# A change to a kernel

A Trainium2 kernel in raw Bass. Each change is traced through the code before it is run; then its result is given, and at the end why.

## The inputs

From the reference program:

~~~python
D_MODEL = 1024
BATCH = 1
SEQ = 256
DEPTH = 1
D_MIX = D_MODEL
D_MLSTM = D_MIX // 2
D_DIFF = D_MIX - D_MLSTM
ML_HEADS = 4
ML_HD = D_MLSTM // ML_HEADS
CONV_W = 4
CHUNK = 128
DA_HEADS = 4
DA_VD = D_DIFF // DA_HEADS
DA_QD = DA_VD // 2
Q_BLOCK = 128
REL_BUCKETS = 32
REL_MAX_DIST = 128
N_GROUPS = 4
EXP_PER_GROUP = 8
N_EXPERTS = N_GROUPS * EXP_PER_GROUP
TOP_K_FINE = 2
D_FF_EXP = 512
EPS = 1e-6
SUBLN_EPS = 1e-5
IN_COLS = 3 * D_MLSTM + 3 * D_DIFF
DEPTH_2 = 2
PLE_DIM = 256
D_FF = 2816
ROPE_THETA = 10000.0
RET_THETA = 10000.0
N_NORMS = 7
A_HEADS = 4
A_DK = 128
A_DV = 128
A_CHUNK = 64
B_Q_HEADS = 8
B_KV_HEADS = 2
B_HEAD_DIM = 64
B_WINDOW = 128
B_BLOCK = 128
C_HEADS = 4
C_DK = 256
C_DV = 512
C_CHUNK = 128
N_EVEN = (DEPTH_2 + 1) // 2
N_ODD = DEPTH_2 // 2
A_KW = A_HEADS * A_DK
A_VW = A_HEADS * A_DV
B_QW = B_Q_HEADS * B_HEAD_DIM
B_KW = B_KV_HEADS * B_HEAD_DIM
EVEN_IN = 2 * A_KW + 2 * A_VW + B_QW + 2 * B_KW
EVEN_OUT = A_VW + B_QW
C_KW = C_HEADS * C_DK
def setup_inputs(seed=0):
    out = dict(first_inputs(seed))
    for name, value in second_inputs(seed + 1).items():
        if name != "x":
            out[name + "_2"] = value
    return out
def setup_inputs(seed=0):
    import zlib
    import numpy as np
    out = dict(_drawn_inputs(seed))
    spreads = {}
    factors = {'b_rg': 3.401,
     'b_re': 3.521,
     'hgrn_lb_2': 6.872,
     'conv_b': 5.058,
     'm_norm_g': 3.312,
     'm_skip': 12.664,
     'da_norm_g': 2.976,
     'norm2_g': 2.815}
    for name, (base, spread) in spreads.items():
        noise = np.random.default_rng([zlib.crc32(name.encode()), seed]).standard_normal(out[name].shape)
        drawn = base * np.exp(spread * noise) if base else spread * noise
        out[name] = __import__('jax').numpy.asarray(drawn.astype(out[name].dtype))
    for name, factor in factors.items():
        out[name] = (out[name] * factor).astype(out[name].dtype)
    return out
~~~

## The kernel

This version passes the check below. Parts that the changes do not touch are left out, as marked.

~~~python
from contextlib import ExitStack
import numpy as np
import concourse.bass as bass
from concourse import mybir
ALU = mybir.AluOpType
ACT = mybir.ActivationFunctionType
F32 = mybir.dt.float32
F32R = mybir.dt.float32r
I32 = mybir.dt.int32
AX = mybir.AxisListType.X
P = 128
T = 256
NT = T // P
D = 1024
KC = D // P
UNIT = 2048
RING = 6
NH = 4
FF = 2816
FB = FF // 256
E = 32
CAP = 64
ROUNDS = T // CAP
BIG = 1.0e6
NEG = -1.0e30
EPS = 1e-6
SUBLN_EPS = 1e-5
LAM0 = 0.8 - 0.6
TWO_PI = 6.283185307179586
COLS = {}
def _table(entries):
    parts, at = [], 0
    for name, a in entries:
        a = np.asarray(a, np.float32)
        full = np.zeros((P, a.shape[1]), np.float32)
        full[:a.shape[0]] = a
        COLS[name] = (at, a.shape[1])
        at += a.shape[1]
        parts.append(full)
    return np.concatenate(parts, axis=1)
def _tables():
    i = np.arange(P)
    j = np.arange(2 * P)
    upto = (i[:, None] <= i[None, :]).astype(np.float32)
    always = _table([
        ("ident", np.eye(P)),
        ("mask3", np.concatenate([upto, np.ones((P, P)), upto], axis=1)),
# ... lines 48 to 53 stand in the diff
    large = 16 + (np.log(np.maximum(n, 1).astype(np.float32) / 16) / np.float32(np.log(8.0)) * 16).astype(np.int32)
    buckets = np.zeros((33, 384), np.float32)
    buckets[np.where(n < 16, n, np.minimum(large, 31)), m] = 1.0
    buckets[32, m] = m > T - 1
    first = _table([(f"sel{h}", (np.arange(NH)[:, None] == h) * np.ones((1, P))) for h in range(NH)]
                   + [("buckets", buckets), ("flip", np.eye(P)[::-1])])
    dist = i[:, None] + P - j[None, :]
    band = np.where((dist >= 0) & (dist < P), 0.0, NEG)
    rot = np.zeros((P, P), np.float32)
    for f in range(P):
        rot[f + 32 if f % 64 < 32 else f - 32, f] = -1.0 if f % 64 < 32 else 1.0
    dup = [(np.arange(P)[:, None] == 64 * g + i[None, :] % 64) for g in range(2)]
    second = _table([
        ("band3", np.concatenate([band[:, P:], band], axis=1)),
        ("rot", rot), ("dup0", dup[0]), ("dup1", dup[1]),
        ("duprot0", rot[:, i % 64]), ("duprot1", rot[:, 64 + i % 64]),
        ("freq_b", (10000.0 ** (-np.arange(0, 64, 2, dtype=np.float32) / np.float32(64)))[i % 32][:, None]),
        ("freq_c", (10000.0 ** (-np.linspace(0.0, 1.0, P, dtype=np.float32)))[:, None]),
    ])
    return always, first, second
def _decays():
    lg = np.log1p(-np.exp2(-5.0 - np.arange(NH, dtype=np.float32))).astype(np.float32)
    d = (np.arange(T)[None, :] - np.arange(P)[:, None]).astype(np.float32)
    out = np.where(d[None] >= 0, np.exp(np.maximum(d, 0.0)[None] * lg[:, None, None]), 0.0) / 16.0
# ... lines 78 to 84 stand in the diff
    scratch_dram = nc.dram_tensor("bias_rows", (NH, 384), F32, kind="Internal").ap()
    ctx = ExitStack()
    with ctx:
        def sb(name, shape, dt=F32):
            return ctx.enter_context(nc.sbuf_tensor(name, shape, dt))
        signals = {}
        def sig(name):
            if name not in signals:
                signals[name] = ctx.enter_context(nc.semaphore(name))
            return signals[name]
        ring_at = (nc.sbuf_base + 31) // 32 * 32
        raw = sb("raw", [P, RING, UNIT])
        wl = nc.alloc_sbuf_tensor_at("wl", [P, RING, UNIT], F32R, offset=ring_at)
        wh = sb("wh", [P, RING, UNIT], F32R)
        mring = nc.alloc_sbuf_tensor_at("mring", [P, 2 * RING + 4, UNIT], F32, offset=ring_at)
        aa = sb("aa", [P, 16, 2, T], F32R)
        ah, al = aa[:, :, 0, :], aa[:, :, 1, :]
        x = sb("x", [P, NT, D])
        arena_at = (nc.sbuf_base + 31) // 32 * 32
        arena = sb("arena", [P, 12288])
        scr = sb("scr", [P, 2048])
        cA = sb("cA", [P, ALWAYS.shape[1]])
        cB = sb("cB", [P, SECOND.shape[1]])
        gb = sb("gb", [P, D])
        vrow = gb[:, 0:256]
        vcol = sb("vcol", [P, 256])
        sm = sb("sm", [P, 176])
        nrounds_i = sb("nrounds_i", [1, 8], I32)
        acc = ctx.enter_context(nc.psum_tensor("acc", [P, 4, 512], F32))
        pw = ctx.enter_context(nc.psum_tensor("pw", [P, 4, 512], F32))
        def two(ap):
            return ap.rearrange("p (c t) -> p c t", c=2)
        def cst(name):
            c0, n = COLS[name]
            if name in ALWAYS_NAMES:
                return cA[:, c0:c0 + n]
            return cB[:, c0:c0 + n]
        ident = cst("ident")
        rd = ah[:, :, :].bitcast(F32)
        pF = arena[:, 0:5120]
        F_C, F_V, F_Z, F_Q, F_K = 0, 1024, 2048, 3072, 4096
        vd = arena[:, 5120:6144].rearrange("p (t n) -> p t n", t=NT)
        cact = arena[:, 6144:7168]
# ... lines 128 to 139 stand in the diff
        btile = gb[:, :].rearrange("p (h j) -> p h j", h=NH)
        gbias = sm[:, 0:2]
        lamq = sm[:, 2:6]
        relb = sm[:, 6:10]
        brow = arena[:, 11368:11752]
        gu = arena[:, 0:512]
        hid = arena[:, 512:1024].rearrange("p (e c s) -> p e c s", e=2, c=4)
        sel = arena[:, 1536:1792].rearrange("p (t e s) -> p t e s", t=NT, e=2)
        gate_now = arena[:, 1792:1796].rearrange("p (t e) -> p t e", t=NT)
        selT = nc.alloc_sbuf_tensor_at("selT", [P, T], F32R, offset=arena_at + 4 * 2048)
        y_hi = nc.alloc_sbuf_tensor_at("y_hi", [P, D], F32R, offset=arena_at + 4 * 6144)
        y_lo = nc.alloc_sbuf_tensor_at("y_lo", [P, D], F32R, offset=arena_at + 4 * 7168)
        slot_gate = sm[:, 56:57]
        gate_all = arena[:, 2560:2820].rearrange("p (t e) -> p t e", t=NT)
        pos_all = arena[:, 2820:3080].rearrange("p (t e) -> p t e", t=NT)
        wr = arena[:, 3080:3368].rearrange("p (c g) -> p c g", g=36)
        br = arena[:, 3368:3404]
        rt = arena[:, 3404:4096]
        h2 = arena[:, 4096:6144].rearrange("p (t k f) -> p t k f", t=NT, k=KC)
        h2T = arena[:, 6144:8192].rearrange("p (c t) -> p c t", c=KC)
        masks = rt[:, 264:328].rearrange("p (t e) -> p t e", t=NT)
        gate_tok, hid_rows = (scr[:, k:k + 512].rearrange("p (t n) -> p t n", t=NT) for k in (0, 1024))
        silu_s = arena[:, 8192:8448].rearrange("p (c s) -> p c s", c=4)
        held = (arena[:, 10240:12288], scr[:, :])
        xg = arena[:, 8704:9728].rearrange("p (k s) -> p k s", k=KC)
        zr = ctx.enter_context(nc.sbuf_tensor("zr", [P, P], F32R))
        sinks = sm[:, 160:168]
# ... lines 167 to 199 left out
        M_SLOT = [4, 5, 10, 11, 0, 6, 1, 7, 2, 8, 3, 9]
# ... lines 201 to 217 left out
            def more(self, name, n=1):
                self.seen[name] = self.seen.get(name, 0) + n
                self.eng.wait_ge(sig(name), self.seen[name])
# ... lines 221 to 236 left out
        def _(sp):
            w = Waits(sp)
            def load(ep, u, src, it=0, shape="p k n -> p (k n)"):
# ... lines 240 to 242 left out
                slot = u % RING
                k = src.shape[1]
                dst = raw[:, slot, :].rearrange("p (k n) -> p k n", k=k)
                sp.dma_start(dst[:, :, 0:src.shape[2]], src).then_inc(sig(f"{ep}_landed{slot}"), 16)
# ... lines 247 to 253 left out
            def expert_unit(n, x, dst_slot=None, landed="m_landed"):
                if n < 8:
                    wt = (a["w_eg"], a["w_eu"])[n % 2]
                    k0 = 4 * (n % 4 // 2)
                    src = wt[0, bass.ds(x, 1)].rearrange("o (p k) n -> p (o k) n", k=KC)[:, k0:k0 + 4, :]
                else:
                    k0 = 2 * ((n - 8) // 2)
                    src = a["w_ed"][0, bass.ds(x, 1)].rearrange("o (p k) n -> p (o k) n", k=4)[:, k0:k0 + 2, :]
                slot = M_SLOT[n] if dst_slot is None else dst_slot
                space = held[n] if dst_slot == "held" else mring[:, slot, :]
                dst = space.rearrange("p (k n) -> p k n", k=src.shape[1])
                sp.dma_start(dst, src).then_inc(sig(f"{landed}{n}"), 16)
# ... lines 266 to 341 left out
                        load("b", u + 2, w2v[:, bass.ds(it * 2 + par, 1)].rearrange("p o k n -> p (o k) n"), it)
                load("b", u0 + 32, rows_unit(w2, 20))
            for l in range(2):
                ffn(l, 1)
                if l == 0:
                    w1, w2 = a["even_w_in_2"][0], a["even_w_out_2"][0]
                else:
                    w1, w2 = a["odd_w_in_2"][0], a["odd_w_out_2"][0]
                for j in range(UB[(l, "mix_out")] - UB[(l, "mix_in")]):
                    load("b", UB[(l, "mix_in")] + j, cols_unit(w1, (ODD_ORDER if l else EVEN_ORDER)[j] * 256))
                for j in range(UB[(l, "ffn2")] - UB[(l, "mix_out")]):
                    load("b", UB[(l, "mix_out")] + j, rows_unit(w2, 2 * j if l else (2 * j + 4) % 8))
                ffn(l, 2)
                load("b", UB[(l, "ple_proj")], rows_unit(a["ple_w_proj_2"][l], 0))
                for j in range(4):
                    load("b", UB[(l, "ple_gate")] + j, rows_unit(a["ple_w_gate_2"][l], 2 * j))
            for t in range(NT):
                for half in range(2):
                    sp.wait_ge(sig("out_ready"), 2 * t + half + 1)
                    part = slice(half * 512, (half + 1) * 512)
                    sp.dma_start(out_v[:, t, part], x[:, t, part]).then_inc(sig("out_stored"), 16)
            sp.wait_ge(sig("out_stored"), 64)
        @block.gpsimd
        def _(pool):
            w = Waits(pool)
            def small(dst, src, name):
                pool.dma_start(dst, src, allow_slow_non_contiguous=True).then_inc(sig(name), 16)
# ... lines 369 to 374 stand in the diff
            small(vrow[112:120, 0:128], a["norm1_g"].rearrange("l (c p) -> (l c) p", p=P), "gain_rows")
            small(vrow[V_CW:V_CW + 16, 128:256], a["conv_w"].rearrange("l j (c p) -> (l j c) p", p=P), "rows")
            small(vrow[V_CB:V_CB + 4, 128:256], a["conv_b"].rearrange("l (c p) -> (l c) p", p=P), "rows")
            small(vrow[V_MG:V_MG + 4, 128:256], a["m_norm_g"].rearrange("l (c p) -> (l c) p", p=P), "rows")
            small(vrow[V_SK:V_SK + 4, 128:256], a["m_skip"].rearrange("l (c p) -> (l c) p", p=P), "rows")
            small(vrow[V_DA:V_DA + 1, 128:256], a["da_norm_g"], "rows")
            small(vrow[V_LB:V_LB + 8, 128:256], a["hgrn_lb_2"].rearrange("l (c p) -> (l c) p", p=P), "rows")
            small(vrow[V_HG:V_HG + 1, 128:256], a["hgrn_onorm_g_2"], "rows")
            small(vrow[V_RG:V_RG + 4, 128:256], a["ret_onorm_g_2"].rearrange("l (c p) -> (l c) p", p=P), "rows")
            pool.wait_ge(sig("a_landed1"), 16)
# ... lines 385 to 391 stand in the diff
            small(relb[0:32, :], a["rel_bias"], "relb")
            w.more("bias_rows")
            pool.dma_start(scratch_dram, brow[0:NH, :]).then_inc(sig("bias_stored"), 16)
            pool.wait_ge(sig("bias_stored"), 16)
            small(btile, bass.AP(scratch_dram.tensor, 0, [[1, P], [384, NH], [1, T]]), "btile")
            w.more("btile_used")
            gain(a["norm2_g"], 0)
            small(wr[:, :, 0:4], a["w_rg"][0].rearrange("(p c) g -> p c g", c=KC), "router")
            small(wr[:, :, 4:36], a["w_re"][0].rearrange("(p c) g j -> p c (g j)", c=KC), "router")
            small(br[:, 0:4], bass.AP(a["b_rg"].tensor, 0, [[0, P], [1, 4]]), "router")
            small(br[:, 4:36], bass.AP(a["b_re"].tensor, 0, [[0, P], [1, 32]]), "router")
            w.more("gain_free")
            gain(a["normf_g"], 0)
            small(cB[:, :], a["consts_second"], "consts")
            for l in range(2):
                w.more("gain_free")
                gain(a["norm_g_2"], (l * 7 + 1) * D)
                if l == 0:
                    pos_dst = arena[:, 7168:7424].bitcast(I32)
                else:
                    pos_dst = scr[:, 512:768].bitcast(I32)
                w.more("pos_space")
                small(pos_dst, bass.AP(a["positions_2"].tensor, 0, [[0, P], [1, T]]), "pos")
                if l == 0:
                    small(sinks, bass.AP(a["attn_sinks_2"].tensor, 0, [[0, P], [1, 8]]), "pos")
                else:
                    small(cB[:, 0:DECAYS.shape[1]], a["decays"], "pos")
# ... lines 419 to 428 left out
                small(arena[:, 2048:2560].rearrange("p (t n) -> p t n", t=NT),
# ... lines 430 to 433 left out
        def _(pe):
            w = Waits(pe)
            def mm(out, lhs, rhs, start=True, stop=True):
                return pe.matmul(out, lhs, rhs, start=start, stop=stop, skip_group_check=True)
# ... lines 438 to 530 left out
            for t in range(NT):
                w.more("xn_ready")
                for c in range(KC):
                    last = pe.transpose(turned_at(c, t * P, (t + 1) * P), xn[:, t, c * P:(c + 1) * P], ident)
                    if t == 0 and c == KC - 1:
                        w.more("gain_rows", 32)
                        pe.transpose(acc[:, 2, 0:P], vrow[:, 0:P], ident).then_inc(sig("gains_turned"), 1)
# ... lines 538 to 566 left out
            def turn_heads(src, dst):
                w.more("heads_normed")
                for h in range(NH):
                    for t in range(NT):
                        last = pe.transpose(dst[:, h // 2, (h % 2) * T + t * P:(h % 2) * T + (t + 1) * P],
                                            src[:, t, h, :], ident)
# ... lines 573 to 585 left out
            def diff_out(h):
                w.more("weights_ready")
                turned = acc[:, 0, :] if h < 3 else pw[:, 2, :]
                for t in range(3):
                    last = pe.transpose(turned[:, t * P:(t + 1) * P], dmix[:, t * P:(t + 1) * P], ident)
# ... lines 591 to 600 left out
                    q = pF[64 * c:64 * c + 64, F_Q + h * T:F_Q + (h + 1) * T]
                    k = pF[64 * c:64 * c + 64, F_K + h * T:F_K + (h + 1) * T]
                    mm(b[:, 0:P], q[:, 0:P], k[:, 0:P])
                    last = mm(b[:, P:P + T], q[:, P:T], k)
                last.then_inc(sig("pairs_ready"), 1)
            keep_clock(20, acc[:, 3, :])
            project(0)
            project(1)
            w.more("rows", 128)
            pe.transpose(acc[:, 0, 0:P], vrow[:, P:2 * P], ident).then_inc(sig("rows_turned"), 1)
            project(2)
            w.more("consts_first", 16)
            w.more("relb", 16)
            w.more("relb_neg")
            mm(acc[0:NH, 3, 0:384], relb[0:33, :], cst("buckets")[0:33, :]).then_inc(sig("psum_for_dve"), 1)
            project(3)
            w.more("mweights", 80)
            w.more("cact")
            w.more("bias_rows")
            for j in range(2):
                for h in range(NH):
                    last = mm(acc[:, 2 * j + h // 2, (h % 2) * T:(h % 2 + 1) * T], mqk[:, (j * NH + h) * P:(j * NH + h + 1) * P],
                              cact[:, h * T:(h + 1) * T])
            last.then_inc(sig("qk_psum"), 1)
            project(4)
            w.more("qm")
            w.more("km")
# ... lines 628 to 634 stand in the diff
            for t in range(NT):
                for h in range(NH):
                    last = pe.transpose(acc[:, 2 + t, h * P:(h + 1) * P],
# ... lines 638 to 644 stand in the diff
                last = mm(pw[:, 2 + half, :], cst("flip"), gb[:, half * 512:(half + 1) * 512])
            last.then_inc(sig("psum_for_act"), 1)
            project(6)
            w.more("gate_rows")
            for t in range(NT):
                pe.transpose(acc[:, 1, t * 4:t * 4 + 4], a_row[:, t * P:(t + 1) * P], ident[0:NH, 0:NH])
                pe.transpose(acc[:, 1, 8 + t * 4:12 + t * 4], nm_row[:, t * P:(t + 1) * P], ident[0:NH, 0:NH])
            w.more("vt1", 2)
            for h in range(NH):
                last = mm(acc[:, 2 + h // 2, (h % 2) * T:(h % 2 + 1) * T], cst(f"sel{h}")[0:NH, :], mx_row)
            last.then_inc(sig("psum_for_dve"), 1)
            evacuated(6)
            w.more("bias_ready")
            diff_logits(0)
            project(7)
            w.more("exponents_ready", 4)
            mlstm_scores(0)
            mlstm_scores(1)
            w.more("pairs_used")
            mlstm_scores(2)
            mlstm_scores(3)
            evacuated(7)
            diff_out(0)
            for h in range(NH):
                mlstm_values(h)
            project(8)
# ... lines 671 to 695 left out
            def turn_h2(t, half):
                w.more("h2_ready")
                for c in range(4 * half, 4 * half + 4):
                    last = pe.transpose(pw[:, 2 * t + half, (c % 4) * P:(c % 4 + 1) * P], h2[:, t, c, :], ident)
# ... lines 700 to 714 left out
            routed(1, 1).then_inc(sig("psum_for_dve"), 1)
            keep_clock(22, pw[:, 3, :])
            w.more("masks")
            ones = cst("mask3")[:, P:2 * P]
            mm(acc[:, 1, 0:32], cst("before"), masks[:, 0, :])
            mm(acc[:, 1, 32:64], cst("before"), masks[:, 1, :], True, False)
            mm(acc[:, 1, 32:64], ones, masks[:, 0, :], False, True)
            mm(acc[:, 1, 64:96], ones, masks[:, 0, :], True, False)
            mm(acc[:, 1, 64:96], ones, masks[:, 1, :], False, True).then_inc(sig("psum_for_dve"), 1)
# ... lines 724 to 754 left out
            def turn_gated(e):
                for c in range(4):
                    last = pe.transpose(pw[:, GU_BANK[e], c * P:(c + 1) * P], gu[:, c:512:4], ident)
                last.then_inc(sig("gu_turned"), 1)
            def down(twos, odd):
                for j in range(2):
                    for e in range(2):
                        down_landed(8 + 2 * j + e, twos, odd)
                    for cc in range(2):
                        c = 2 * j + cc
                        for half in range(2):
                            for e in range(2):
                                n = 8 + 2 * j + e
                                slot = M_SLOT[n] if odd else 2 * RING + n - 8
                                wt = mring[:, slot, cc * D + half * 512:cc * D + (half + 1) * 512]
# ... lines 770 to 779 left out
            def slots_turned(i):
                pe.wait_ge(sig("gate_now"), i + 1)
                pe.wait_ge(sig("sel_ready"), i + 1)
                for t in range(NT):
                    pe.transpose(pw[:, 3, t * P:(t + 1) * P], sel[:, t, :, :].rearrange("p e s -> p (e s)"), ident)
# ... lines 785 to 864 left out
            def ffn(l, n, idx):
# ... lines 866 to 876 left out
                def step(it, b, last=False):
# ... lines 878 to 882 left out
                    if by_tile:
                        w.more("dve_for_pe", 2)
                        for c in range(2):
                            for t in range(NT):
                                turned = pe.transpose(acc[:, 0, c * T + t * P:c * T + (t + 1) * P], hid_rows[:, t, c * P:(c + 1) * P], ident)
# ... lines 888 to 904 left out
                if n == 2:
                    w.more("p_loaded", 16)
                    pe.wait_ge(sig("ff_gate"), activations(idx, FB - 1))
                    for c in range(2):
                        for t in range(NT):
                            last = pe.transpose(pw[:, 0, c * T + t * P:c * T + (t + 1) * P], pt[:, t, c * P:(c + 1) * P], ident)
                    last.then_inc(sig("psum_for_act"), 1)
                last_rows("b", ((u0 + 31, 10), (u0 + 32, 8)), lambda i: pe.wait_ge(sig("ff_ready"), activations(idx, FB - 2 + i)))
            def ple(l):
# ... lines 914 to 923 left out
                def turn_plain(t):
                    for c in range(KC):
                        last = pe.transpose(plain_turned(t, c), x[:, t, c * P:(c + 1) * P], ident)
# ... lines 927 to 949 left out
            def even():
# ... lines 951 to 959 left out
                def rotated():
                    evacuated(3)
                    for c in range(4):
                        mm(acc[:, c // 2, (c % 2) * T:(c % 2 + 1) * T], cst("rot"), qb[:, c * T:(c + 1) * T])
                    for g in range(2):
                        mm(acc[:, 2, g * T:(g + 1) * T], cst(f"dup{g}"), kb)
                        last = mm(acc[:, 3, g * T:(g + 1) * T], cst(f"duprot{g}"), kb)
                    last.then_inc(sig("psum_for_dve"), 1)
# ... lines 968 to 978 left out
                def values(s):
                    for h in (2 * s, 2 * s + 1):
                        w.more("weights_ready")
                        for j in range(3):
                            last = pe.transpose(acc[:, h % 2, j * P:(j + 1) * P], swl[h % 2][:, j * P:(j + 1) * P], ident)
# ... lines 984 to 1053 left out
            def odd():
# ... lines 1055 to 1080 left out
                def turn_head(h):
# ... lines 1082 to 1084 left out
                    for cc in range(4):
                        for t in range(NT):
                            last = pe.transpose(pw[:, 2 + cc // 2, (cc % 2) * T + t * P:(cc % 2) * T + (t + 1) * P],
                                                oo[:, t * 4 + h, cc * P:(cc + 1) * P], ident)
# ... lines 1089 to 1148 left out
        def _(act):
# ... lines 1150 to 1160 left out
            def silu_table():
                act.activation(sm[:, 170:171], cst("tie")[:, 0:1], ACT.Silu)
            def sqrt_table():
                act.activation(sm[:, 171:172], cst("tie")[:, 0:1], ACT.Sqrt)
# ... lines 1165 to 1178 left out
            def evac_in(p):
                u = FIRST_ORDER[p]
                used("a", p)
                src = pw[:, p % 2, :]
                if u in (4, 5):
                    act.activation(pF[:, u * 512:(u + 1) * 512], src, ACT.Tanh, scale=0.5).then_inc(sig("proj_evac"), 1)
                elif u < 10:
                    act.activation(pF[:, u * 512:(u + 1) * 512], src, ACT.Copy).then_inc(sig("proj_evac"), 1)
                else:
                    act.activation(vd[:, :, (u - 10) * 256:(u - 9) * 256], src.rearrange("p (t n) -> p t n", t=NT),
                                   ACT.Copy).then_inc(sig("proj_evac"), 1)
            def num_copy(h):
                w.more("heads_ready")
                bank = (acc[:, 2, :], acc[:, 3, :], pw[:, 2, :], pw[:, 3, :])[h]
                src = bank[:, 0:258].rearrange("p (t d) -> p t d", t=NT)
                act.activation(sm[:, 32:40].rearrange("p (t h) -> p t h", t=NT)[:, :, h:h + 1], src[:, :, P:P + 1],
                               ACT.Copy).then_inc(sig("den_copied"), 1)
                w.more("den_copied")
                act.activation(ob[:, :, h, :], src[:, :, 0:P], ACT.Copy).then_inc(sig("heads_copied"), 1)
# ... lines 1198 to 1204 left out
                    act.activation(lo[:, c, P:P + T], lo[:, c, P:P + T], ACT.Exp, bias=sm[:, k + 2:k + 3],
                                   accum_out=sm[:, k + 10:k + 11]).then_inc(sig("exponentials"), 1)
            def diff_copies(h):
                w.more("weights_turned_psum")
                turned = acc[:, 0, :] if h < 3 else pw[:, 2, :]
                act.activation(dmixT, turned[:, 0:384], ACT.Copy).then_inc(sig("weights_turned"), 1)
                w.more("heads_ready")
                b = acc[:, 1, (h % 2) * T:(h % 2 + 1) * T] if h < 3 else pw[:, 3, 0:T]
                act.activation(ob2[:, :, h, :], b.rearrange("p (t d) -> p t d", t=NT), ACT.Copy).then_inc(sig("heads_copied"), 1)
            def gated_highs(heads):
                for h in heads:
                    w.more("head_gated")
                    act.activation(ah[:, 8 + h, :], arena[:, F_C + h * T:F_C + (h + 1) * T], ACT.Copy, scale=0.5).then_inc(sig("high"), 1)
            w.passed("first_tile")
            for p in range(1, 7):
                split("a", p)
                if p == 6:
                    w.more("qk_psum")
                    act.activation(qm.rearrange("p (b n) -> p b n", b=2), acc[:, 0:2, :], ACT.Copy).then_inc(sig("qm"), 1)
                if p >= 2:
                    evac_in(p - 2)
                if p == 3:
                    w.more("rows_turned")
                    act.activation(vcol[:, P:2 * P], acc[:, 0, 0:P], ACT.Copy).then_inc(sig("vcol"), 1)
                if p == 4:
                    w.more("dve_result")
# ... lines 1231 to 1237 stand in the diff
            act.activation(vt1[:, :, :, 0:P], acc[:, 2:4, :].rearrange("p t (h d) -> p t h d", h=NH), ACT.Copy).then_inc(sig("vt1"), 1)
            w.more("dve_result")
            act.activation(scr[0:NH, 1024:1280], scr[0:NH, 1280:1536], ACT.Exp, scale=-1.0).then_inc(sig("gate_exp"), 1)
            w.more("gate_exp")
            act.activation(scr[0:NH, 1280:1536], scr[0:NH, 1024:1280], ACT.Ln, bias=1.0).then_inc(sig("act_result"), 1)
            evac_in(5)
            w.more("psum_for_act")
            act.activation(gb[:, :].rearrange("p (b n) -> p b n", b=2), pw[:, 2:4, :], ACT.Copy).then_inc(sig("bias_ready"), 1)
            split("a", 8)
            evac_in(6)
            w.more("gate_cols")
            act.activation(sm[:, 24:32], sm[:, 24:32], ACT.Exp).then_inc(sig("floor"), 1)
            for h in range(NH):
                w.more("exponents_ready")
                act.activation(mw[h], mw[h], ACT.Exp, scale=-1.0).then_inc(sig("exponentials"), 1)
            diff_exps(0)
            split("a", 9)
            evac_in(7)
            diff_copies(0)
            for h in range(NH):
                num_copy(h)
            split("a", 10)
            evac_in(8)
            w.more("sum_ready")
            for g in range(2 * NH):
                act.activation(square_out[:, g, :], ob[:, g // NH, g % NH, :], ACT.Square, bias=sm[:, 40 + g:41 + g],
# ... lines 1264 to 1440 left out
            def gated_rms(u, col=None):
                for t in range(NT):
                    act.activation(sm[:, 158:159], cst("tie")[:, 0:1], ACT.Sigmoid)
# ... lines 1444 to 1489 left out
            def even():
# ... lines 1491 to 1494 left out
                def evac(p):
# ... lines 1496 to 1501 left out
                    src = pw[:, p % 2 if p > 1 else 2, :]
                    tt = src.rearrange("p (t n) -> p t n", t=NT)
                    if j in (4, 5):
                        ins = act.activation(ia[:, :, (j - 4) * 256:(j - 3) * 256], tt, ACT.Copy)
                    elif j == 10:
                        act.activation(kb, src[:, 0:T], ACT.Copy).then_inc(sig("kb"), 1)
                        w.more("kb")
                        ins = act.activation(vb, src[:, T:2 * T].rearrange("p (t n) -> p t n", t=NT), ACT.Copy)
                    else:
                        c0 = j * 512 if j < 4 else (j - 2) * 512
                        func = {0: ACT.Copy, 1: ACT.Sigmoid, 3: ACT.Silu, 4: ACT.Copy}[j // 2]
                        ins = act.activation(arena[:, c0:c0 + 512], src, func)
# ... lines 1514 to 1638 left out
        def _(dve):
# ... lines 1640 to 1672 left out
            dve.tensor_tensor_reduce(scr[:, D:2 * D], x[:, 0, :], x[:, 0, :], 1.0 / D, EPS,
                                     ALU.mult, ALU.add, sm[:, 10:11]).then_inc(sig("meansq_ready"), 1)
# ... lines 1675 to 1687 left out
            def bias_rows():
                w.more("psum_for_dve")
                dve.tensor_copy(brow[0:NH, :], acc[0:NH, 3, 0:384]).then_inc(sig("bias_rows"), 1)
            def convolution():
                w.more("proj_evac", 2)
                w.more("vcol")
                for s in range(4):
                    for c in range(4):
                        src, dst = pF[:, F_C + c * T:F_C + (c + 1) * T], cact[:, c * T:(c + 1) * T]
                        tap = small_col(V_CW + (3 - s) * 4 + c)
                        if s == 0:
                            ins = dve.tensor_scalar(dst, src, tap, small_col(V_CB + c), ALU.mult, ALU.add)
                        else:
                            ins = dve.scalar_tensor_tensor(dst[:, s:T], src[:, 0:T - s], tap, dst[:, s:T], ALU.mult, ALU.add)
                        ins.then_inc(sig("dve_step"), 1)
                    w.more("dve_step", 4)
                dve.sem_inc(sig("dve_result"), 1)
            def lam():
                then(dve.tensor_tensor(sm[:, 92:93], sm[:, 90:91], sm[:, 91:92], ALU.subtract))
                then(dve.tensor_scalar(sm[:, 92:93], sm[:, 92:93], LAM0, None, ALU.add))
                then(dve.tensor_scalar(sm[:, 93:94], small_col(V_DA), 1.0 - LAM0, None, ALU.mult))
                dve.sem_inc(sig("lam"), 1)
            def gate_rows():
                w.more("psum_for_dve")
                f, g_abs, g_ln, g_i = (scr[0:NH, k:k + T] for k in (768, 1280, 1280, 1536))
                ones_row = scr[0:NH, 1792:2048]
                dve.memset(ones_row, 1.0).then_inc(sig("dve_step"), 1)
                then(dve.tensor_scalar(f, acc[0:NH, 0, T:2 * T], gbias[0:NH, 1:2], None, ALU.add), n=2)
                then(dve.tensor_scalar(g_abs, f, -1.0, None, ALU.mult))
                dve.tensor_tensor(g_abs, f, g_abs, ALU.max).then_inc(sig("dve_result"), 1)
                dve.tensor_scalar(g_i, acc[0:NH, 0, 0:T], gbias[0:NH, 0:1], None, ALU.add).then_inc(sig("dve_step"), 1)
                then(dve.tensor_scalar(f, f, 0.0, None, ALU.min), n=2)
                w.more("act_result", 2)
                then(dve.tensor_tensor(f, f, g_ln, ALU.subtract))
                fsum = scr[0:NH, 1024:1280]
                then(dve.tensor_tensor_scan(fsum, ones_row, f, 0.0, ALU.mult, ALU.add))
                then(dve.tensor_tensor(a_row, g_i, fsum, ALU.subtract))
                then(dve.tensor_tensor_scan(mx_row, ones_row, a_row, 0.0, ALU.mult, ALU.max))
                then(dve.tensor_tensor(nm_row, fsum, mx_row, ALU.add))
                then(dve.tensor_scalar(nm_row, nm_row, -1.0, None, ALU.mult))
                dve.sem_inc(sig("gate_rows"), 1)
            for p in range(1, 4):
                split("a", p)
            convolution()
            w.more("mweights", 80)
            dve.tensor_tensor(sm[0:64, 88:90], lamq[0:64, 0:4:2], lamq[0:64, 1:4:2], ALU.mult).then_inc(sig("lam_prod"), 1)
            bias_rows()
            for p in range(4, 7):
                split("a", p)
            w.more("qk_psum")
            dve.tensor_copy(km.rearrange("p (b n) -> p b n", b=2), acc[:, 2:4, :]).then_inc(sig("km"), 1)
            dve.memset(vt1[:, :, :, P:P + 1], 1.0).then_inc(sig("vt1"), 1)
            split("a", 7)
            gate_rows()
            split("a", 8)
            lam()
            w.more("psum_for_dve")
            dve.tensor_copy(sm[:, 16:32], acc[:, 1, 0:16]).then_inc(sig("gate_cols"), 1)
            w.more("gate_cols")
            dve.wait_ge(sig("bias_stored"), 16)
# ... lines 1748 to 1750 left out
                dve.tensor_scalar(e[:, 0:T], mrow, sm[:, 16 + h:17 + h], 0.0, ALU.subtract, ALU.max).then_inc(sig("dve_step"), 1)
                then(dve.tensor_scalar(e[:, T:T + P], mrow[:, P:T], sm[:, 20 + h:21 + h], 0.0, ALU.subtract, ALU.max), n=2)
                dve.sem_inc(sig("exponents_ready"), 1)
            def diff_max(h):
# ... lines 1755 to 1758 left out
                for t, (c0, n) in enumerate(((0, P), (P, T))):
                    bias = btile[:, h, T - n:T].unsqueeze(1).broadcast_to([P, 2, n])
                    dve.scalar_tensor_tensor(lo[:, :, c0:c0 + n], b[:, :, c0:c0 + n], 64 ** -0.5, bias, ALU.mult, ALU.add).then_inc(sig("dve_step"), 1)
# ... lines 1762 to 1772 left out
                    dve.tensor_scalar(lo[:, 1, c0:c0 + n], lo[:, 1, c0:c0 + n], sm[:, 113 + 2 * t:114 + 2 * t], None, ALU.mult).then_inc(sig("dve_step"), 1)
# ... lines 1774 to 1782 left out
            for h in range(NH):
                w.more("exponentials")
                then(dve.tensor_tensor(mw[h], mw[h], cst("mask3"), ALU.mult))
# ... lines 1786 to 1792 left out
            for h in range(NH):
                dve.tensor_scalar(arena[:, F_C + h * T:F_C + (h + 1) * T], cact[:, h * T:(h + 1) * T], small_col(V_SK + h), None,
# ... lines 1795 to 1815 left out
            dve.tensor_scalar(sm[:, 64:72], sm[:, 64:72], 1.0 / P, EPS, ALU.mult, ALU.add).then_inc(sig("dve_result"), 1)
# ... lines 1817 to 1820 left out
            then(dve.tensor_tensor(obf, obf, bc(means), ALU.add))
# ... lines 1822 to 1826 left out
            def head_rstd(src, eps):
                sq = scr[:, 0:1024].rearrange("p (g d) -> p g d", g=8)
                then(dve.tensor_tensor(sq, src, src, ALU.mult))
                then(dve.reduce_sum(sm[:, 64:72], sq, AX))
                dve.tensor_scalar(sm[:, 64:72], sm[:, 64:72], 1.0 / P, eps, ALU.mult, ALU.add).then_inc(sig("dve_result"), 1)
                w.more("act_result")
                then(dve.reciprocal(sm[:, 80:88], sm[:, 72:80]))
                dve.tensor_tensor(src, src, bc(sm[:, 80:88]), ALU.mult).then_inc(sig("heads_normed"), 1)
            def y_of(h):
                return arena[:, F_C + h * T:F_C + (h + 1) * T]
            def gated(heads):
                for h in heads:
                    dve.scalar_tensor_tensor(y_of(h), pF[:, F_Z + h * T:F_Z + (h + 1) * T], 1.0, y_of(h), ALU.add,
# ... lines 1840 to 1846 left out
            for h in range(NH):
                src = acc[:, 2 + h // 2, (h % 2) * T:(h % 2 + 1) * T]
                dve.scalar_tensor_tensor(y_of(h), src, small_col(V_MG + h), y_of(h), ALU.mult, ALU.add).then_inc(sig("dve_step"), 1)
# ... lines 1850 to 1878 left out
            def sum_halves(t):
                w.more("squares", 2)
                dve.tensor_tensor(sm[:, 10 + t:11 + t], sm[:, 152 + 2 * t:153 + 2 * t], sm[:, 153 + 2 * t:154 + 2 * t],
                                  ALU.add).then_inc(sig("sum_ready"), 1)
# ... lines 1883 to 1886 left out
            for t in range(NT):
# ... lines 1888 to 1891 left out
                for h, xh in halves(t):
                    dve.tensor_tensor(xh, xh, acc[:, 2 * t + h, :], ALU.add).then_inc(sig("x_new"), 1)
# ... lines 1894 to 1903 left out
            w.more("psum_for_dve")
            w.more("router", 64)
            lr = rt[:, 0:72].rearrange("p (t n) -> p t n", t=NT)
            for t in range(NT):
                dve.tensor_tensor(lr[:, t, :], acc[:, 0, t * 36:(t + 1) * 36], br, ALU.add).then_inc(sig("dve_step"), 1)
# ... lines 1909 to 1913 left out
            def first_max(src, n, top, hot, tie):
                then(dve.tensor_reduce(top, src, AX, ALU.max))
                then(dve.tensor_tensor(hot, src, wide(top, n), ALU.is_equal))
                then(dve.tensor_tensor(hot, hot, tie.unsqueeze(1).broadcast_to([P, NT, n]), ALU.mult))
                then(dve.tensor_reduce(rt[:, 84:86], hot, AX, ALU.max))
                then(dve.tensor_tensor(hot, hot, wide(rt[:, 84:86], n), ALU.is_equal))
            tie4, tie8 = cst("tie")[:, 0:4], cst("tie")[:, 4:12]
# ... lines 1921 to 1935 left out
            then(dve.scalar_tensor_tensor(rest, hot1, NEG, sel8, ALU.mult, ALU.add))
# ... lines 1937 to 1946 left out
            then(dve.tensor_tensor(both, hot1, hot2, ALU.add))
# ... lines 1948 to 1952 left out
            then(dve.tensor_scalar(rt[:, 230:232], rt[:, 82:84], 1.0, None, ALU.add))
# ... lines 1954 to 1956 left out
            w.more("psum_for_dve")
            for t in range(NT):
                dve.scalar_tensor_tensor(pos_all[:, t, 0:32], masks[:, t, :], -BIG, acc[:, 1, t * 32:(t + 1) * 32], ALU.mult, ALU.add).then_inc(sig("dve_step"), 1)
            then(dve.tensor_reduce(rt[:, 256:257], acc[:, 1, 64:96], AX, ALU.max), n=3)
            dve.sem_inc(sig("positions_read"), 1)
            slots = cst("slot")[:, 0:CAP].unsqueeze(1).unsqueeze(1).broadcast_to([P, NT, 2, CAP])
# ... lines 1963 to 1968 left out
            then(dve.tensor_tensor(hot1, hot1, hot2, ALU.add))
            in_group(hot1, gate_all)
            for r in range(1, ROUNDS):
                dve.tensor_scalar(pos_all[:, :, r * 32:(r + 1) * 32], pos_all[:, :, 0:32], -float(r * CAP), None, ALU.add).then_inc(sig("dve_step"), 1)
                dve.tensor_copy(gate_all[:, :, r * 32:(r + 1) * 32], gate_all[:, :, 0:32]).then_inc(sig("dve_step"), 1)
                dve.tensor_scalar(rt[:, 256 + r:257 + r], rt[:, 256:257], r * CAP + 0.5, None, ALU.is_gt).then_inc(sig("dve_step"), 1)
# ... lines 1975 to 2004 left out
            def diagonal(t):
                sum_halves(t)
                rstd(t)
                dve.tensor_scalar(diag[:, t, :], ident, sm[:, 14 + t:15 + t], None, ALU.mult).then_inc(sig("diag_ready"), 1)
            for t in range(NT):
                dve.wait_ge(sig("scattered"), t + 1)
                for h, xh in halves(t):
                    dve.tensor_tensor(xh, xh, acc[:, 2 * t + h, :], ALU.add).then_inc(sig("x_new"), 1)
# ... lines 2013 to 2028 left out
            def normed_half(t, h):
                dve.scalar_tensor_tensor(x[:, t, h * 512:(h + 1) * 512], scr[:, t * D + h * 512:t * D + (h + 1) * 512],
                                         sm[:, 14 + t:15 + t], x[:, t, h * 512:(h + 1) * 512],
                                         ALU.mult, ALU.add).then_inc(sig("x_new"), 1)
            def add_normed(u, normed=True, col=None, spare=0):
                w.more("gain_loaded", 16)
                for t in range(NT):
# ... lines 2036 to 2042 left out
                    dve.tensor_tensor(scr[:, t * D:t * D + 512], acc[:, 2 * t, :], gb[:, 0:512], ALU.mult).then_inc(sig("dve_step"), 1)
# ... lines 2044 to 2050 left out
                    dve.tensor_tensor(sm[:, 10 + t:11 + t], sm[:, 152 + 2 * t:153 + 2 * t], sm[:, 153 + 2 * t:154 + 2 * t],
                                      ALU.add).then_inc(sig("sum_ready"), 1)
# ... lines 2053 to 2064 left out
                    if normed:
                        sum_halves(t)
                        rstd(t)
                        dve.tensor_scalar(diag[:, t, :], ident, sm[:, 14 + t:15 + t], None, ALU.mult).then_inc(sig("diag_ready"), 1)
# ... lines 2069 to 2084 left out
                        dve.tensor_tensor(scr[:, t * D + h * 512:t * D + (h + 1) * 512], sg[:, t, part], gb[:, part], ALU.mult).then_inc(sig("dve_step"), 1)
# ... lines 2086 to 2161 left out
            def trig_angles(l, freq):
# ... lines 2163 to 2168 left out
                then(dve.tensor_scalar(k, ang, 1.0 / TWO_PI, magic, ALU.mult, ALU.add))
                then(dve.tensor_scalar(k, k, magic, None, ALU.subtract))
                c1 = 6.28125
                c2 = float(np.round((TWO_PI - c1) * 2 ** 20) / 2 ** 20)
                for c in (c1, c2, TWO_PI - c1 - c2):
                    then(dve.scalar_tensor_tensor(ang, k, -c, ang, ALU.mult, ALU.add))
                then(dve.tensor_scalar(ang, ang, 3.1415925, -3.1415925, ALU.min, ALU.max))
                dve.sem_inc(sig("dve_result"), 1)
            def trig_cosines(l):
# ... lines 2178 to 2180 left out
                then(dve.tensor_scalar(cos, cos, -2.0, 1.0, ALU.mult, ALU.add))
            def even():
# ... lines 2183 to 2188 left out
                trig_angles(0, cst("freq_b"))
# ... lines 2190 to 2192 left out
                then(dve.tensor_scalar(sm[:, 128:132], sm[:, 124:128], -1.0, 1.0, ALU.mult, ALU.add))
                b16 = bsum.rearrange("p (g c) -> p g c", c=64)
                kd16 = kd.rearrange("p (g c) -> p g c", c=64)
                def log_sums():
                    w.more("act_result")
                    dve.tensor_scalar(fk, fk, -1.0, 1.0, ALU.mult, ALU.add).then_inc(sig("dve_step"), 1)
                    for g in range(16):
                        dve.tensor_tensor_scan(bsum[:, g * 64:(g + 1) * 64], cst("mask3")[:, P:P + 64], kd[:, g * 64:(g + 1) * 64],
                                               0.0, ALU.mult, ALU.add).then_inc(sig("dve_step"), 1)
# ... lines 2202 to 2207 left out
                    dve.tensor_tensor(qs, qs, eb, ALU.mult).then_inc(sig("dve_step"), 1)
                    dve.tensor_tensor(ks, ks, fk, ALU.mult).then_inc(sig("dve_step"), 1)
                    dve.tensor_tensor(kd, kd, fk, ALU.mult).then_inc(sig("dve_step"), 1)
# ... lines 2211 to 2216 left out
                    dve.tensor_tensor(far[2], kd4[:, :, 1, :], by(2), ALU.mult).then_inc(sig("dve_step"), 1)
                    dve.tensor_tensor(far[0], kd4[:, :, 0, :], by(1), ALU.mult).then_inc(sig("dve_step"), 1)
# ... lines 2219 to 2226 left out
                def roped():
                    w.more("psum_for_dve")
                    q_psum = acc[:, 0:2, :].rearrange("p b (c t) -> p (b c) t", c=2)
                    tmp = scr[:, 0:1024]
                    dve.tensor_tensor(v4(tmp, 4), q_psum, over(sin, 4), ALU.mult).then_inc(sig("dve_step"), 1)
                    dve.tensor_tensor(v4(qr, 4), v4(qb, 4), over(cos, 4), ALU.mult).then_inc(sig("dve_step"), 1)
                    dve.tensor_tensor(v4(kr, 2), v4(acc[:, 2, :], 2), over(cos, 2), ALU.mult).then_inc(sig("dve_step"), 1)
                    dve.tensor_tensor(v4(scr[:, 1024:1536], 2), v4(acc[:, 3, :], 2), over(sin, 2), ALU.mult).then_inc(sig("dve_step"), 1)
                    w.more("dve_step", 4)
                    dve.tensor_tensor(qr, qr, tmp, ALU.add).then_inc(sig("dve_step"), 1)
                    dve.tensor_tensor(kr, kr, scr[:, 1024:1536], ALU.add).then_inc(sig("dve_step"), 1)
                    w.more("dve_step", 2)
                    dve.sem_inc(sig("roped"), 1)
                def forget():
                    w.more("proj_evac", 5)
                    for h in range(NH):
                        f = fk[:, h * T:(h + 1) * T]
                        dve.tensor_scalar(f, f, sm[:, 128 + h:129 + h], sm[:, 124 + h:125 + h], ALU.mult, ALU.add).then_inc(sig("dve_step"), 1)
                    w.more("dve_step", 4)
                    dve.sem_inc(sig("dve_result"), 1)
                def soft(s):
                    for h in (2 * s, 2 * s + 1):
# ... lines 2249 to 2253 left out
                        then(dve.scalar_tensor_tensor(lo, pw[:, 2 + h % 2, 0:384], 64 ** -0.5, cst("band3"), ALU.mult, ALU.add))
# ... lines 2255 to 2259 left out
                def weighed(s):
                    for h in (2 * s, 2 * s + 1):
                        k = 96 + 8 * (h % 2)
                        w.more("exponentials", 3)
                        then(dve.tensor_tensor(sm[:, k + 2:k + 4], sm[:, k + 2:k + 4], sm[:, k + 4:k + 6], ALU.add))
# ... lines 2265 to 2267 left out
                            dve.tensor_scalar(e, e, sm[:, k + 6 + t:k + 7 + t], None, ALU.mult).then_inc(sig("dve_step"), 1)
# ... lines 2269 to 2292 left out
                def masked(h):
# ... lines 2294 to 2296 left out
                    then(dve.tensor_tensor(swl[h % 2], pw[:, 2 + h % 2, 0:384], cst("mask3"), ALU.mult))
# ... lines 2298 to 2323 left out
            def odd():
# ... lines 2325 to 2327 left out
                def turn(c):
                    x1, x2 = (arena[:, (2 * c + k) * T:(2 * c + k + 1) * T] for k in range(2))
                    t1, t2 = scr[:, 512:768], scr[:, 768:1024]
                    dve.tensor_tensor(t1, x2, sin, ALU.mult).then_inc(sig("dve_step"), 1)
                    dve.tensor_tensor(t2, x1, sin, ALU.mult).then_inc(sig("dve_step"), 1)
                    w.more("dve_step", 2)
                    dve.tensor_tensor(x1, x1, cos, ALU.mult).then_inc(sig("dve_step"), 1)
                    dve.tensor_tensor(x2, x2, cos, ALU.mult).then_inc(sig("dve_step"), 1)
                    w.more("dve_step", 2)
                    dve.tensor_tensor(x1, x1, t1, ALU.subtract).then_inc(sig("dve_step"), 1)
                    dve.tensor_tensor(x2, x2, t2, ALU.add).then_inc(sig("dve_step"), 1)
# ... lines 2339 to 2345 left out
                    dve.tensor_tensor(wt[:, 0:T], acc[:, h % 2, 0:T], dec, ALU.mult).then_inc(sig("dve_step"), 1)
                    dve.tensor_tensor(wt[:, T:T + P], acc[:, h % 2, T:T + P], dec[:, 0:P], ALU.mult).then_inc(sig("dve_step"), 1)
# ... lines 2348 to 2366 left out
                for j in range(3, 24):
# ... lines 2368 to 2370 left out
                    if j == 6:
                        trig_angles(1, cst("freq_c"))
# ... lines 2373 to 2398 left out
INPUTS = ["x", "w_in", "conv_w", "conv_b", "w_mq", "w_mk", "w_mgate", "b_mgate", "m_norm_g", "m_skip", "lambda_qk",
# ... lines 2400 to 2403 left out
def kernel(**inputs):
# ... lines 2405 to 2410 left out
    for name, value in given.items():
        v = np.ascontiguousarray(value)
# ... lines 2413 to 2417 left out
~~~

## The check

Each version is built for the chip and then run in the instruction-level simulator with its race detector on. The run must end, and the outputs must be finite and agree with the reference within bounds. A version can fail by a data race, a semaphore race, a deadlock, NaN or inf, wrong values, a read of memory that it has not written, or a refusal by the build. The simulator fills memory that was never written with NaN and refuses most reads of bytes that still belong to an earlier tile. The race detector takes semaphore waits and drains, with what follows from them, as order. Queue order serves between TensorE's matmuls and transposes, except in the row-tile case below; on another engine it does not order a compute instruction's write after an earlier compute instruction's read, whatever the distance. It also counts as data races, when nothing orders them, two engines on one PSUM bank and 32-partition quadrant, reads included; two matmuls from different row tiles of one tiling mode into one bank and quadrant; and two Pool instructions in which different Q7 cores both read or both write the same 16 partitions, the cores being counted from each operand's start partition. A wait on an engine's compute instruction covers its earlier compute instructions. Most reads of SBUF or PSUM bytes last written under another tensor's name are refused, padding included.

## Change 1, to the kernel above

~~~diff
--- before.py
+++ after.py
@@ -48,6 +48,7 @@
         ("before", (i[:, None] < i[None, :])),
         ("slot", np.tile(np.arange(CAP) - BIG, 2)[None, :] * np.ones((P, 1))),
         ("tie", np.concatenate([4 - np.arange(4), 8 - np.arange(8)])[None, :] * np.ones((P, 1))),
+        ("gate_sum", (i[:, None] % 32 == np.arange(8)[None, :])),
     ])
     m = np.arange(2 * T - 1 - P)
     n = np.maximum(T - 1 - m, 0)
@@ -78,7 +79,7 @@
     return np.ascontiguousarray(out.transpose(1, 0, 2).reshape(P, NH * T).astype(np.float32))
 ALWAYS, FIRST, SECOND = _tables()
 DECAYS = _decays()
-ALWAYS_NAMES = ("ident", "mask3", "before", "slot", "tie")
+ALWAYS_NAMES = ("ident", "mask3", "before", "slot", "tie", "gate_sum")
 def two_block_kernel(nc, a, out):
     x_in = a["x"].rearrange("b (t p) d -> p (b t) d", p=P)
     out_v = out.rearrange("b (t p) d -> p (b t) d", p=P)
@@ -128,12 +129,12 @@
         mqk = arena[:, 7168:8192]
         qm, km = arena[:, 8192:9216], arena[:, 9216:10240]
         vt1 = arena[:, 10240:11272].rearrange("p (t h d) -> p t h d", t=NT, h=NH)
-        wg = arena[:, 11272:11368].rearrange("p (c g) -> p c g", g=8)
+        wg = sb("wg", [P, 12, 32])
         a_row, nm_row, mx_row = (scr[0:NH, k * T:(k + 1) * T] for k in range(3))
         mw = [arena[:, k:k + 384] for k in (7168, 7552, 11368, 11752)]
         ob = arena[:, F_V:F_V + 1024].rearrange("p (t h d) -> p t h d", t=NT, h=NH)
         ob2 = arena[:, 9216:10240].rearrange("p (t h d) -> p t h d", t=NT, h=NH)
-        both_gates = arena[0:2 * NH, F_C:F_C + T]
+        gate_parts = arena[:, F_C:F_C + T]
         square_out = arena[:, 7168:8192].rearrange("p (g d) -> p g d", g=8)
         dlog = [a_.rearrange("p (c j) -> p c j", c=2) for a_ in (scr[:, 0:768], arena[:, 8192:8960])]
         dmix, dmixT = scr[:, 768:1152], scr[:, 1152:1536]
@@ -369,6 +370,7 @@
             def gain(vec, offset):
                 small(gb[:, :], bass.AP(vec.tensor, offset, [[0, P], [1, D]]), "gain_loaded")
             pool.memset(vrow, 0.0).then_inc(sig("rows_zero"), 1)
+            pool.memset(wg[:, :, :], 0.0).then_inc(sig("wg_zero"), 1)
             w.more("rows_zero")
             small(cA[:, :], a["consts_always"], "consts")
             small(vrow[0:112, 0:128], a["norm_g_2"].rearrange("l n (c p) -> (l n c) p", p=P), "gain_rows")
@@ -385,7 +387,8 @@
             small(cB[:, 0:FIRST.shape[1]], a["consts_first"], "consts_first")
             small(mqk[:, 0:512].rearrange("p (h n) -> p h n", h=NH), a["w_mq"][0].rearrange("h p n -> p h n"), "mweights")
             small(mqk[:, 512:1024].rearrange("p (h n) -> p h n", h=NH), a["w_mk"][0].rearrange("h p n -> p h n"), "mweights")
-            small(wg, a["w_mgate"][0].rearrange("(c p) g -> p c g", p=P), "mweights")
+            w.more("wg_zero")
+            small(wg[:, :, 0:2 * NH], a["w_mgate"][0].rearrange("(c p) g -> p c g", p=P), "mweights")
             small(gbias[0:NH, :], bass.AP(a["b_mgate"].tensor, 0, [[1, NH], [NH, 2]]), "mweights")
             small(lamq[0:64, :], bass.AP(a["lambda_qk"].tensor, 0, [[1, 64], [64, 4]]), "mweights")
             pool.memset(relb[32:33, :], NEG).then_inc(sig("relb_neg"), 1)
@@ -628,7 +631,7 @@
             evacuated(4)
             for c in range(12):
                 src = (qm, km, pF[:, F_V:F_V + 1024])[c // 4][:, (c % 4) * T:(c % 4 + 1) * T]
-                last = mm(acc[0:2 * NH, 0, 0:T], wg[:, c, :], src, c == 0, c == 11)
+                last = mm(acc[32 * (c % 4):32 * (c % 4 + 1), 0, 0:T], wg[:, c, :], src, c < 4, c >= 8)
             last.then_inc(sig("psum_for_act"), 1)
             w.more("lam_prod")
             mm(acc[:, 1, 16:18], cst("mask3")[0:64, P:2 * P], sm[0:64, 88:90]).then_inc(sig("psum_for_act"), 1)
@@ -638,7 +641,8 @@
                                         pF[:, F_V + h * T + t * P:F_V + h * T + (t + 1) * P], ident)
             last.then_inc(sig("psum_for_act"), 1)
             w.more("gates_copied")
-            mm(acc[0:NH, 0, T:2 * T], ident[0:2 * NH, NH:2 * NH], both_gates).then_inc(sig("psum_for_dve"), 1)
+            mm(acc[0:NH, 0, T:2 * T], cst("gate_sum")[:, NH:2 * NH], gate_parts)
+            mm(acc[0:NH, 0, 0:T], cst("gate_sum")[:, 0:NH], gate_parts).then_inc(sig("psum_for_dve"), 1)
             project(5)
             w.more("btile", 16)
             for half in range(2):
@@ -1231,7 +1235,7 @@
                     act.activation(cact, cact, ACT.Silu).then_inc(sig("cact"), 1)
             split("a", 7)
             w.more("psum_for_act")
-            act.activation(both_gates, acc[0:2 * NH, 0, 0:T], ACT.Copy).then_inc(sig("gates_copied"), 1)
+            act.activation(gate_parts, acc[:, 0, 0:T], ACT.Copy).then_inc(sig("gates_copied"), 1)
             w.more("psum_for_act")
             act.activation(sm[:, 90:92], acc[:, 1, 16:18], ACT.Exp).then_inc(sig("act_result"), 1)
             w.more("psum_for_act")
~~~

### Trace

1. The hunks, in order.
- Table: `gate_sum` joins ALWAYS, [128, 8], 1.0 where `i % 32 == g`. `cA` grows by 8 columns.
- `ALWAYS_NAMES` gains `gate_sum`, so `cst` reads it from `cA`.
- `wg` leaves `arena[:, 11272:11368]` and becomes its own tensor [128, 12, 32].
- `both_gates` (8 partitions) becomes `gate_parts = arena[:, 0:256]` on 128 partitions.
- Pool: memset of `wg`, new semaphore `wg_zero`.
- Pool: waits `wg_zero`, then DMA into `wg[:, :, 0:8]` on `mweights`.
- PE: twelve gate matmuls write `acc[32*(c%4):32*(c%4+1), 0, 0:256]`, start `c < 4`, stop `c >= 8`.
- PE: two summing matmuls into `acc[0:4, 0, 256:512]` and `acc[0:4, 0, 0:256]`. `psum_for_dve` moves to the second.
- ACT: copies `acc[:, 0, 0:256]` into `gate_parts`.

2. Table. `gate_sum` is appended last, so the older column offsets stay. The DMA `small(cA[:, :], a["consts_always"], "consts")` covers the new width. The host lines that supply `consts_always` and PE's wait on `consts` are left out. PE has used `ident` from the same DMA long before the new read.

3. Space. `wg` is 12·32·4 = 1536 bytes per partition and `cA` adds 32. Is there room? In bytes: `raw` 49152, `wh` 49152, `aa` 32768, `x` 8192, `arena` 49152, `scr` 8192, sum 196608. `cA` is 128+384+128+128+12+8 = 788 columns, 3152. `cB` is 384+5·128+2 = 1026 columns, 4104. `gb` 4096, `vcol` 1024, `sm` 704, `nrounds_i` 32, `zr` 512, `wg` 1536. The total is 196608 + 15160 = 211768. The Trainium skill, "SBUF — State Buffer", gives about 208 KiB usable, about 212,800 bytes. That leaves about 1,000 bytes, more than alignment of some fifteen tensors to 32 bytes takes. Lines 167 to 199 are left out and any allocation there is not counted. On the printed lines it fits.

4. Aliases. `mring` spans 16·8192 = 131072 bytes from `ring_at`, exactly `raw`, `wh` and `aa`. `selT`, `y_hi` and `y_lo` lie inside `arena`. `wg` is allocated after `nrounds_i`, outside all of them, so no other name writes its bytes.

5. Writes to `wg`. The memset covers all 384 columns. `w.more("wg_zero")` waits for 1 before the DMA issues, so the DMA lands after the zeros. The DMA count on `mweights` is unchanged: `mqk` twice, `wg`, `gbias`, `lamq`, 5·16 = 80, matching `w.more("mweights", 80)` on PE. PE thereby also follows the memset, through the Pool's wait. Columns 8:32 of every chunk are written zeros when read.

6. Pool neighbours. `pool.memset(vrow, 0.0)` and the new memset run back to back with no wait. Do different Q7 cores write the same 16 partitions? Both operands start at partition 0 and span 128, so core k writes partitions 16k to 16k+15 in both, and the bytes are in different tensors. The later `pool.memset(relb[32:33, :], NEG)` starts at partition 32 and so counts as core 0 on partitions that core 2 wrote in `wg`. It now issues after `w.more("wg_zero")`, which orders it behind the new memset. That wait closes the question.

7. The gate loop by hand.
- c=0: partitions 0:32, `qm` head 0, start.
- c=1: 32:64, start. c=3: 96:128, start.
- c=4: 0:32, `km` head 0, accumulates. c=7: 96:128, accumulates.
- c=8: 0:32, V head 0, stop. c=11: 96:128, stop.

Shapes are lhs [128, 32], rhs [128, 256], out [32, 256]. Does a later start clear an earlier group's bits? The Trainium skill, "PSUM — Partial Sum Buffer", states that a first matmul clears the bank only on the quadrants it writes, and that groups in different quadrants of one bank are independent. Each quadrant gets one start, at its first matmul, so c=4 finds the bits from c=0 set and adds. All twelve contract over rows 0:128, one row tile, so only column tiles differ, which that page allows on one bank. The Trainium skill, "TensorE: Matmul & The Clock Gate", places column tiles at 0, 32, 64 and 96 and measures 4×4 packing, while warning in its XBUS note that quadrant 3 is unsupported for one bus. The output at partition 96 is thus a possible build refusal, against a stated legal position.

8. PSUM order before the loop. Bank 0 is now written on all quadrants. The previous reader is ACT's `qm` copy of `acc[:, 0:2, :]` on all partitions, and PE has `w.more("qm")` above the loop. The increment on the last matmul covers the earlier ones.

9. The ACT copy. It reads partitions 0:128, columns 0:256, all written by the loop. PE meanwhile writes banks 1, 2 and 3, then stops at `w.more("gates_copied")`. Is `arena[:, 0:256]` free? It held projection unit `F_C`, read by DVE's `convolution` on all partitions. ACT waits `dve_result` at p == 4 before the Silu, and the convolution's `sem_inc` follows `w.more("dve_step", 4)`. ACT's own `evac_in` writes there precede it through `proj_evac`. The region is free on every partition.

10. The summing matmuls. Row 32q+g holds quadrant q's partial for gate g. `gate_sum[:, 4:8]` sums rows g, 32+g, 64+g, 96+g for g = 4..7. The rows with `i % 32 >= 8` are finite zeros times 0. The total is the sum over all 12 chunks, as before. The first writes forget gates to columns 256:512. The second starts again, clears bits and not data in quadrant 0, and overwrites columns 0:256 on partitions 0:4 with input gates. Nothing accumulates afterwards, so the forget values survive. DVE reads `acc[0:NH, 0, T:2 * T]` and `acc[0:NH, 0, 0:T]` after `psum_for_dve`, now on the second matmul, count unchanged. The overwrite of 0:256 follows ACT's read through `gates_copied`.

11. Later writers of `gate_parts`. DVE's `m_skip` product writes `arena[:, F_C + h*T ...]` after `gate_rows` consumed `psum_for_dve`, which follows both PE reads. The freed arena columns 11272:11368 have no printed reader. Bank 0 is next written by `diff_out(0)`, behind `w.more("gate_rows")`.

12. Weighing. No fault is certain on the printed lines. Two are possible, both at build: space, with about 1,000 bytes spare on the visible sum, and the fp32 output at partition 96. The riskiest new access is the interleaved accumulation in bank 0, closed by `c < 4` giving one start per quadrant, with the read of the padded columns closed by `w.more("wg_zero")`. The version is expected to pass.

Verdict before the run: it passes the check (chance of passing: 77 in 100).

### Result

The version passed the check. It also gave the right result on a Trainium2 chip.

## Why change 1 passed

A near version failed with a data race:

~~~text
PsumBankConflict: PSUM bank conflict (core 0): PE WRITE(acc) and the earlier Activation READ(acc) both use PSUM bank 1, partitions 0-31, and nothing orders them: the earlier instruction is Activation instruction #31 and engine PE is only synchronized with Activation instructions through #30.
Prior Instruction I-8073 : ACT Activation wait:S[psum_for_act]>=2 out=[dt.float32@sm_set+90:[[176, 128], [1, 2]]] in=[dt.float32@acc_set+528:[[2048, 128], [1, 2]], 0, 1, 0] func=ActivationFunctionType.Exp  update:S[act_result]++1
[cut]
~~~

From that version to this one:

~~~diff
--- before.py
+++ after.py
@@ -643,5 +643,5 @@
             w.more("gates_copied")
             mm(acc[0:NH, 0, T:2 * T], cst("gate_sum")[:, NH:2 * NH], gate_parts)
-            mm(acc[0:NH, 1, T:2 * T], cst("gate_sum")[:, 0:NH], gate_parts).then_inc(sig("psum_for_dve"), 1)
+            mm(acc[0:NH, 0, 0:T], cst("gate_sum")[:, 0:NH], gate_parts).then_inc(sig("psum_for_dve"), 1)
             project(5)
             w.more("btile", 16)
@@ -1720,5 +1720,5 @@
                 then(dve.tensor_scalar(g_abs, f, -1.0, None, ALU.mult))
                 dve.tensor_tensor(g_abs, f, g_abs, ALU.max).then_inc(sig("dve_result"), 1)
-                dve.tensor_scalar(g_i, acc[0:NH, 1, T:2 * T], gbias[0:NH, 0:1], None, ALU.add).then_inc(sig("dve_step"), 1)
+                dve.tensor_scalar(g_i, acc[0:NH, 0, 0:T], gbias[0:NH, 0:1], None, ALU.add).then_inc(sig("dve_step"), 1)
                 then(dve.tensor_scalar(f, f, 0.0, None, ALU.min), n=2)
                 w.more("act_result", 2)
~~~

The tight spot is the bank of the second summing matmul. PE's last wait on ScalarE before it is `w.more("gates_copied")`, raised by the copy of `acc[:, 0, 0:T]`. ScalarE's next instruction, the Exp of `acc[:, 1, 16:18]`, is not covered. `mm(acc[0:NH, 0, 0:T], ...)` stays in bank 0, whose last ScalarE reader is that copy.

The deciding rule comes from the check and from the Trainium skill, "PSUM — Partial Sum Buffer": two engines may not touch one bank and quadrant unordered, even at disjoint columns. The message agrees with it.

The near version wrote `acc[0:NH, 1, T:2 * T]`. The message names the Exp, I-8073, reading `acc_set+528` (512 + 16, bank 1), as Activation #31, with PE synchronized only through #30, likely the gate copy. The message as shown does not name the PE writer, but that matmul is the only PE line that differs from the passing version, so it is the writer. The near version's DVE read of bank 1 also precedes `w.more("act_result", 2)`, a likely second conflict (not run). In the passing version PE's next printed bank 1 writes follow `w.more("gate_rows")`, which DVE raises after that wait.

The second start clears bits, not data, so the forget gates in columns 256:512 survive, and `c < 4` gives each quadrant one start.

The trace in hindsight. The forecast was right. Step 10 decided it: "The overwrite of 0:256 follows ACT's read through `gates_copied`", with step 7's one start per quadrant. The sums of 788 and 1026 columns and 211768 bytes recount correctly.

The build and the chip run settle both open doubts, space and the output at partition 96. Step 10 did not note that the wait leaves ScalarE's Exp on bank 1 uncovered.

Steps 2 and 3 rested on left-out lines and said so. Step 11's "Bank 0 is next written by `diff_out(0)`" also did, without saying so: the banks of `diff_logits(0)` and `mlstm_scores` are not printed.

To carry over. When a change adds a matmul into PSUM, list the other engines' earlier accesses to that bank and quadrant, disjoint columns included, and check that PE's waits before the matmul cover each of them: by a wait on a compute instruction or an explicit drain at or after it in that engine's order, or, as with `gate_rows`, on a signal that an engine raises after such a wait or, for its own accesses, after a drain.
